# A change to a kernel

A Trainium2 kernel in Tile for eight cores. Each change is traced through the code before it is run; then its result is given, and at the end why.

## The inputs

From the reference program:

~~~python
D_MODEL = 1024
BATCH = 1
SEQ = 2048
DEPTH = 1
CHUNK = 64
PLE_DIM = 256
CONV_WIDTH = D_MODEL // 2
CONV_GROUPS = 8
CONV_K = 3
RWKV_WIDTH = D_MODEL - CONV_WIDTH
RWKV_HEAD = 64
RWKV_HEADS = RWKV_WIDTH // RWKV_HEAD
DECAY_LORA = 64
AICL_LORA = 64
GATE_LORA = 128
D_FF = 2816
FFN_CONV_K = 3
NORM_EPS = 1e-6
GN_EPS = 64e-5
RWKV_COLS = 3 * RWKV_WIDTH + DECAY_LORA + AICL_LORA + GATE_LORA
IN_COLS = 3 * CONV_WIDTH + RWKV_COLS
kernel_name = "hymba_shortconv_rwkv7_convffn_ple"
_drawn_inputs = setup_float32
def setup_float32(seed: int = 0) -> dict:
    key = jax.random.key(0)
    ks = jax.random.split(key, 32)
    n = lambda k, shape, scale: jax.random.normal(k, shape, jnp.float32) * scale
    gain = lambda k, shape: 1.0 + 0.02 * jax.random.normal(k, shape, jnp.float32)
    L = DEPTH
    return {
        "x": n(ks[0], (BATCH, SEQ, D_MODEL), 1.0),
        "p": n(ks[1], (DEPTH, BATCH, SEQ, PLE_DIM), 1.0),
        "mix_norm_g": gain(ks[2], (L, D_MODEL)),
        "w_in": n(ks[3], (L, D_MODEL, IN_COLS), D_MODEL ** -0.5),
        "conv_mix_w": n(ks[4], (L, CONV_K, CONV_WIDTH), CONV_K ** -0.5),
        "rwkv_mu": jax.random.uniform(ks[5], (L, RWKV_COLS), jnp.float32),
        "rwkv_w0": jax.random.uniform(ks[6], (L, RWKV_WIDTH), jnp.float32, -4.0, 1.0),
        "rwkv_w_up": n(ks[7], (L, DECAY_LORA, RWKV_WIDTH), 0.1 * DECAY_LORA ** -0.5),
        "rwkv_a0": n(ks[8], (L, RWKV_WIDTH), 0.5),
        "rwkv_a_up": n(ks[9], (L, AICL_LORA, RWKV_WIDTH), 0.5 * AICL_LORA ** -0.5),
        "rwkv_g_up": n(ks[10], (L, GATE_LORA, RWKV_WIDTH), GATE_LORA ** -0.5),
        "rwkv_k_k": 0.85 + n(ks[11], (L, RWKV_WIDTH), 0.05),
        "rwkv_k_a": 1.0 + n(ks[12], (L, RWKV_WIDTH), 0.05),
        "rwkv_r_k": n(ks[13], (L, RWKV_HEADS, RWKV_HEAD), 0.1),
        "rwkv_gn_w": gain(ks[14], (L, RWKV_WIDTH)),
        "rwkv_gn_b": n(ks[15], (L, RWKV_WIDTH), 0.02),
        "w_out": n(ks[16], (L, D_MODEL, D_MODEL), D_MODEL ** -0.5),
        "ffn_norm_g": gain(ks[17], (L, D_MODEL)),
        "ffn_w_up": n(ks[18], (L, D_MODEL, 2 * D_FF), D_MODEL ** -0.5),
        "ffn_conv_w": n(ks[19], (L, FFN_CONV_K, 2 * D_FF), FFN_CONV_K ** -0.5),
        "ffn_conv_b": n(ks[20], (L, 2 * D_FF), 0.02),
        "ffn_w_down": n(ks[21], (L, D_FF, D_MODEL), D_FF ** -0.5),
        "ple_w_proj": n(ks[22], (L, PLE_DIM, D_MODEL), PLE_DIM ** -0.5),
        "ple_norm_g": gain(ks[23], (L, D_MODEL)),
        "ple_gate_norm_g": gain(ks[24], (L, D_MODEL)),
        "ple_w_gate": n(ks[25], (L, D_MODEL, D_MODEL), D_MODEL ** -0.5),
        "final_norm_g": gain(ks[26], (D_MODEL,)),
    }
def setup_float32(seed=0):
    import zlib
    import numpy as np
    out = dict(_drawn_inputs(seed))
    spreads = {}
    factors = {'rwkv_w_up': 8.0,
     'rwkv_k_k': 7.025,
     'rwkv_k_a': 3.366,
     'rwkv_gn_w': 8.0,
     'rwkv_gn_b': 8.0,
     'ffn_norm_g': 4.933,
     'ffn_conv_b': 4.942,
     'ple_norm_g': 64.0,
     'ple_gate_norm_g': 64.0,
     'final_norm_g': 7.856}
    for name, (base, spread) in spreads.items():
        noise = np.random.default_rng([zlib.crc32(name.encode()), seed]).standard_normal(out[name].shape)
        drawn = base * np.exp(spread * noise) if base else spread * noise
        out[name] = __import__('jax').numpy.asarray(drawn.astype(out[name].dtype))
    for name, factor in factors.items():
        out[name] = (out[name] * factor).astype(out[name].dtype)
    return out
def setup_inputs():
    return {k: jnp.asarray(v).astype(jnp.bfloat16) for k, v in setup_float32(0).items()}
~~~

## The kernel

This version passes the check below. Parts that the changes do not touch are left out, as marked.

~~~python
import numpy as np
import concourse.bass as bass
import concourse.tile as tile
from concourse import mybir
from concourse.libnrt import ArmIdentity
from concourse.kernels.custom_comms.operand import get_peer_info
F32 = mybir.dt.float32
F16 = mybir.dt.float16
BF = mybir.dt.bfloat16
AF = mybir.ActivationFunctionType
OP = mybir.AluOpType
KAP = 0.5 * float(np.exp(-0.5))
EPS = 1e-6
GN_EPS = 64e-5
# ... lines 15 to 17 left out
def _consts():
    i = np.arange(128)
    ident = (i[:, None] == i[None, :]).astype(np.float32)
    q = i % 64
    t = np.arange(64)
    su = (t[None, :] > q[:, None]).astype(np.float32)
    iu = (t[None, :] >= q[:, None]).astype(np.float32)
    sl = (t[None, :] < q[:, None]).astype(np.float32)
    mask = np.concatenate([su, iu, su, iu], 1)
    mlow = sl
    blk = ((i[:, None] // 64) == (i[None, :] // 64)).astype(np.float32)
    cen = ident - blk / 64.0
    sel0 = ((i[:, None] < 64) & (i[None, :] == i[:, None])).astype(np.float32)
# ... lines 31 to 37 stand in the diff
    pa = {(a.node_id_4, a.logical): a.pa for a in arms}
    route, total = {}, set()
    for a in arms:
        me = a.logical % 8
        route[int(a)] = (me, get_peer_info(a.pa, pa[(a.node_id_4, a.logical - me)]))
    for a in arms:
        if a.logical % 8 == 0:
            mine = [route[int(b)] for b in arms if b.node_id_4 == a.node_id_4 and b.logical // 8 == a.logical // 8]
            total.add(sum(p.peer_dma_mask.bit_count() for m, p in mine if m))
    assert len(total) == 1
    return route, total.pop()
def kernel(tc, ins, outs):
    nc = tc.nc
    V, S, G, PE, SY = nc.vector, nc.scalar, nc.gpsimd, nc.tensor, nc.sync
# ... lines 52 to 57 left out
    cpool = tc.alloc_tile_pool(name="const", bufs=1)
    wpool = tc.alloc_tile_pool(name="wts", bufs=13)
    ppool = tc.alloc_tile_pool(name="pers", bufs=1)
    psum = tc.alloc_tile_pool(name="ps", bufs=4, space=bass.MemoryType.PSUM)
    psum2 = tc.alloc_tile_pool(name="ps2", bufs=2, space=bass.MemoryType.PSUM)
    psum3 = tc.alloc_tile_pool(name="ps3", bufs=2, space=bass.MemoryType.PSUM)
    def ps(dt=F32):
        if dt == F32:
            return psum.tile([128, 512], F32, name="ps", tag="ps")
        return psum.tile([128, 1024], dt, name="ps16", tag="ps")
    def pc2(dt=F32):
        return psum2.tile([128, 512 if dt == F32 else 1024], dt, name="pc", tag="pc")
    def pcv(dt=F32):
        return psum3.tile([128, 512 if dt == F32 else 1024], dt, name="pv", tag="pv")
    x_in, x_d = ins["x"], None
    rpool = tc.alloc_tile_pool(name="rwkv", bufs=1)
# ... lines 74 to 77 left out
    def warm_act(func, dep):
        n = dep.shape[0]
        S.activation(warm[0:n, 0:1], dep, func, scale=0.0, bias=one[0:n, :])
# ... lines 81 to 88 left out
    S.dma_start(out=g_mix[:], in_=ins["mix_norm_g"][0, :].partition_broadcast(128))
# ... lines 90 to 93 left out
    for tt in range(2):
        SY.dma_start(out=xt[:, tt, :], in_=x_in[0, bass.ds(row0 + tt * 128, 128), :])
    roff = SY.snap((pid * 256 + 2046) % 2048)
    SY.dma_start(out=xh[:], in_=x_in[0, bass.ds(roff, 2), :], cond=pid > 0, bounds_check="skip_entire_dma")
    cst = cpool.tile([128, cdat.shape[1]], F16, name="cst")
    S.dma_start(out=cst[:, 0:128], in_=cdram[:, 0:128])
    ident = cst[:, 0:128]
    mask = cst[:, 128:384]
    blk = cst[:, 384:512]
    cen = cst[:, 512:640]
    sel = [cst[:, 640:768], cst[:, 768:896]]
    ii = cst[:, 896:960]
# ... lines 106 to 111 stand in the diff
        t = (pool or cpool).tile([128, 1024], BF, name=name)
        (eng or S).dma_start(out=t[:], in_=ap.partition_broadcast(128))
        return t
    prow = rpool.tile([42, 128], BF, name="prow")
    specs = [("rwkv_mu", 14), ("rwkv_w0", 4), ("rwkv_a0", 4), ("rwkv_k_k", 4), ("rwkv_k_a", 4),
# ... lines 117 to 119 left out
    for nm, n in specs:
        G.dma_start(out=prow[r:r + n, :], in_=ins[nm][0, :].rearrange("(n p) -> n p", p=128))
        off[nm] = r
        r += n
    SY.dma_start(out=prow[r:r + 4, :], in_=ins["rwkv_r_k"][0].rearrange("h k -> (h k)").rearrange("(n p) -> n p", p=128))
    off["rk"] = r
    r += 4
    SY.dma_start(out=cst[:, 128:], in_=cdram[:, 128:])
    wup = cpool.tile([128, 512], BF, name="wup")
    aup = cpool.tile([128, 512], BF, name="aup")
    gup = cpool.tile([128, 512], BF, name="gup")
    frow = rpool.tile([88, 2, 128], BF, name="frow")
    crow = rpool.tile([12, 128], BF, name="crow")
    pt = ppool.tile([128, 2, 256], BF, name="pt")
# ... lines 134 to 139 stand in the diff
        G.dma_start(out=pt[:], in_=ins["p"][0, 0].rearrange("(t q) d -> q t d", q=128))
        G.dma_start(out=frow[0:88, 0, :], in_=ins["ffn_conv_w"][0, 0:2, :].rearrange("j c -> (j c)").rearrange("(n p) -> n p", p=128))
        G.dma_start(out=crow[:], in_=ins["conv_mix_w"][0].rearrange("j c -> (j c)").rearrange("(n p) -> n p", p=128))
        G.dma_start(out=frow[0:44, 1, :], in_=ins["ffn_conv_w"][0, 2, :].rearrange("(n p) -> n p", p=128))
        G.dma_start(out=frow[44:88, 1, :], in_=ins["ffn_conv_b"][0, :].rearrange("(n p) -> n p", p=128))
        return gbc("g_ple", ins["ple_norm_g"][0, :], eng=G), gbc("g_ffn", ins["ffn_norm_g"][0, :], eng=G)
    def wload(src, kk, pool=None, after=None):
        t = (pool or wpool).tile([128, 2048], BF, name="w", tag="w")
        if after is not None:
            G.tensor_copy(t[0:2, 0:1], after[:, 0:1])
        v = t[:].rearrange("p (k c) -> p k c", k=kk)
        SY.dma_start(out=v, in_=src)
# ... lines 152 to 156 left out
    wk = win(2048, 2)
    wr = win(1536, 2)
# ... lines 159 to 169 left out
    def rstd_of(ss, n, tag):
        ms = ppool.tile([128, n], F32, name="ms_" + tag)
        V.tensor_scalar(ms[:], ss, 1.0 / 1024.0, EPS, OP.mult, OP.add)
        rs = ppool.tile([128, n], F32, name="rs_" + tag)
        G.tensor_tensor(rs[:], ms[:], nh[:, 0:n], OP.pow)
        return rs
# ... lines 176 to 181 left out
    for tt in range(3):
# ... lines 183 to 188 left out
    for tt in range(3):
# ... lines 190 to 194 left out
        pt_ = ps(F16)
        for k in range(8):
            PE.transpose(pt_[:, k * n:(k + 1) * n], hrow[0:n, tt, k * 128:(k + 1) * 128], ident[0:n, 0:n])
        dst = hT[:, :, 2 + tt * 128:130 + tt * 128] if tt < 2 else hT[:, :, 0:2]
        sv = pt_[:, 0:8 * n].rearrange("p (k t) -> p k t", k=8)
        if tt == 0:
            S.copy(dst, sv)
# ... lines 202 to 214 stand in the diff
    PE.transpose(prt[:, 0:42], prow[:], identb[0:42, 0:42])
    par = cpool.tile([128, 64], F32, name="par")
    V.tensor_copy(par[:, 0:42], prt[:, 0:42])
    omu = cpool.tile([128, 14], F32, name="omu")
    V.tensor_scalar(omu[:], par[:, 0:14], -1.0, 1.0, OP.mult, OP.add)
    def pc(nm, i):
        return par[:, off[nm] + i:off[nm] + i + 1]
    hw0 = cpool.tile([128, 8], F32, name="hw0")
    V.tensor_scalar_mul(hw0[:], par[:, off["rwkv_w0"]:off["rwkv_w0"] + 8], 0.5)
    V.tensor_scalar_mul(hw0[:, 4:8], hw0[:, 4:8], -1.0)
# ... lines 225 to 232 stand in the diff
    blkr = rpool.tile([128, 4, 128], F16, name="blkr")
    cw = cpool.tile([128, 12], F32, name="cw")
    def late_consts():
        fp = ps(BF)
        PE.transpose(fp[:, 0:12], crow[:], identb[0:12, 0:12])
        V.tensor_copy(cw[:], fp[:, 0:12])
        for i in range(2):
            fp = ps(BF)
            PE.transpose(fp[:, 0:88], frow[:, i, :], identb[0:88, 0:88])
            V.tensor_copy(fpar[:, 88 * i:88 * i + 88], fp[:, 0:88])
        V.tensor_scalar_mul(fv[:, :, 22:44], fv[:, :, 22:44], ASC)
        for j in range(4):
            V.tensor_scalar_mul(blkr[:, j, :], blk, pc("rk", j))
    ET = mybir.EngineType
    order1 = tc.manual_schedule(engines={ET.PE, ET.Activation, ET.DVE, ET.Pool})
    order1.__enter__()
    def proj(w, n, pool=ps):
        p_ = pool()
        for ko in range(8):
            PE.matmul(p_[:, 0:258], lhsT=w[n // 2][:, ko, (n % 2) * 128:(n % 2) * 128 + 128], rhs=hT[:, ko, :], start=ko == 0, stop=ko == 7)
        return p_
    zs = rpool.tile([128, 14, 256], F16, name="zs")
    tmpz = tc.alloc_tile_pool(name="tmpz", bufs=3)
    dpool = tc.alloc_tile_pool(name="dtmp", bufs=2)
    def lerp(p_, m):
        t0 = tmpz.tile([128, 256], F16, name="t0")
        S.activation(t0[:], p_[:, 2:258], AF.Copy, scale=omu[:, m:m + 1])
        V.scalar_tensor_tensor(zs[:, m, :], p_[:, 1:257], par[:, m:m + 1], t0[:], OP.mult, OP.add)
    def v3(ap):
        return ap.rearrange("p (c t) -> p c t", c=4)
# ... lines 263 to 274 stand in the diff
    Bh = rpool.tile([128, 4, 256], BF, name="Bh", tag="Bh")
    Kh = rpool.tile([128, 4, 256], BF, name="Kh", tag="Kh")
    Bb = rpool.tile([128, 4, 256], F16, name="Bb", tag="Bb")
    Kb = rpool.tile([128, 4, 256], F16, name="Kb", tag="Kb")
    bon = rpool.tile([128, 4, 256], F16, name="bon", tag="bon")
    dcol = rpool.tile([128, 4, 4], F32, name="dcol")
    yT = rpool.tile([128, 8, 256], F16, name="yT")
    scr = rpool.tile([128, 4608], F32, name="scr", tag="rcv")
# ... lines 283 to 316 stand in the diff
    def prep_r(j):
        V.tensor_tensor(v3(AR[:, 0, j, :]), v3(kkr[:, j, :]), ep[:, j, :, 0:64], OP.mult)
        V.tensor_tensor(v3(AR[:, 1, j, :]), v3(zs[:, j, :]), ep[:, j, :, 1:65], OP.mult)
# ... lines 320 to 371 stand in the diff
    S.activation(tg[:], zs[:, 13, :], AF.Tanh, scale=0.5)
    vraw = [dpool.tile([128, 258], F16, name="vr%d" % n, bufs=1) for n in range(4)]
    for n in range(4):
        p_ = proj(wv, n)
        S.copy(vraw[n][:], p_[:, 0:258])
    def mix_v():
        for n in range(4):
            t0 = tmpz.tile([128, 256], F16, name="t0")
            V.tensor_scalar_mul(t0[:], vraw[n][:, 2:258], omu[:, 8 + n:9 + n])
            V.scalar_tensor_tensor(zs[:, 8 + n, :], vraw[n][:, 1:257], par[:, 8 + n:9 + n], t0[:], OP.mult, OP.add)
    later = []
    def conv_steps():
        for n in range(4):
            got = []
            for nm, w in (("cg", wc), ("cx", wx), ("cb", wb)):
                p_ = pcv()
# ... lines 388 to 407 stand in the diff
        for _ in range(n):
            if next(filler, 0) == 0:
                break
# ... lines 411 to 418 stand in the diff
        (S.copy if cnt[0] % 2 else V.tensor_copy)(dst, src)
    HALF = (((0, 0), (1, 1)), ((1, 0), (0, 1)))
    def pairs():
        for hp in HALF:
# ... lines 423 to 425 left out
    X0 = rpool.tile([128, 16, 128], F16, name="X0", tag="Xa")
    Vp = rpool.tile([128, 16, 128], F16, name="Vp")
    G.memset(Vp[:, :, 0:64], 0.0)
    Vt = Vp[:, :, 64:128]
    Bt = rpool.tile([128, 16, 64], F16, name="Bt", tag="tha")
    Kt = rpool.tile([128, 16, 64], F16, name="Kt", tag="nb")
    GM = rpool.tile([128, 16, 4, 64], F16, name="GM", tag="GM")
    PP = rpool.tile([128, 4, 16, 64], F16, name="PP", tag="PP")
    P = [PP[:, 0, :, :], PP[:, 1, :, :]]
    PT = [PP[:, 2, :, :], PP[:, 3, :, :]]
    TT = [rpool.tile([128, 16, 64], F16, name="TT%d" % i, tag="TT%d" % i) for i in range(2)]
# ... lines 437 to 457 left out
    def gram_out(jp, w, pe):
        for e in range(2):
            u0 = 8 * w + 4 * jp + e
            pv_ = pe[e][:].rearrange("p (u a t) -> p u a t", u=2, a=4)
            n = 4 * jp + 2 * w + e
            V.tensor_tensor(GM[:, u0:u0 + 3:2, 0::2, :], pv_[:, :, 0::2, :], m4(mask[:, 0:64]), OP.mult)
            S.copy(stg[:, n, :, :, :], pv_[:, :, 1::2, :])
            masks.append((u0, stg[:, n, :, :, :]))
    def tokmaj(srct, dst, dt, idn, ev):
        p_ = ps(dt)
        for w in range(2):
            for j in range(4):
                PE.transpose(p_[:, (4 * w + j) * 128:(4 * w + j + 1) * 128], srct[:, j, 128 * w:128 * w + 128], idn)
# ... lines 471 to 500 stand in the diff
            u = 8 * w + hd
# ... lines 502 to 521 stand in the diff
        PTc, PTn = PT[(lv - 1) % 2], PT[lv % 2]
        Tc, Tn = TT[(lv - 1) % 2], TT[lv % 2]
        def pt_of(sl, u):
            return GM[sl, u, 0, :] if lv == 1 else PTc[sl, u, :]
        pp = [ps(), ps()]
        for w, hd, c, sl in pairs():
# ... lines 528 to 546 stand in the diff
            tokmaj(Kb, Kt[:], F16, ident, S.copy)
        for w, hd, c, sl in pairs():
            u = 8 * w + hd
# ... lines 550 to 556 stand in the diff
    def rh_add(c4, lt, rt, last):
        sl = slice(64 * (c4 % 2), 64 * (c4 % 2) + 64)
        for hd in range(8):
            u = 8 * (c4 // 2) + hd
            PE.matmul(pr[c4][:, 64 * hd:64 * hd + 64], lhsT=lt[sl, u, :], rhs=rt[sl, u, :], start=False,
                      stop=last and hd == 7, skip_group_check=True)
    def rh_start(c4, pool):
        pr[c4] = pool()
        PE.matmul(pr[c4][:], lhsT=isum, rhs=dg[c4], start=True, stop=False, skip_group_check=True)
        rh_add(c4, Vp, Kt, False)
    rh_start(1, pcv)
    rh_start(2, pcv)
    X = rpool.tile([128, 16, 128], F16, name="X", tag="Pa")
    for g in range(2):
        px_ = [ps(), ps()]
        for hp in HALF:
            for i in range(4):
                for w, c in hp:
                    u = 8 * w + 4 * g + i
                    sl = slice(64 * c, 64 * c + 64)
# ... lines 577 to 587 stand in the diff
        PE.matmul(ov[:, :, 0:64], lhsT=isum[:, 0:64], rhs=dg[0][:, 4 * g:4 * g + 4, :], start=True, stop=False, skip_group_check=True)
        for i in range(4):
            hd = 4 * g + i
            PE.matmul(ov[:, i, 64:128], lhsT=Kt[0:64, hd, :], rhs=Vt[0:64, hd, :], start=False, stop=False, skip_group_check=True)
    for g in range(2):
# ... lines 593 to 596 left out
        ev(T[1][0:64, 4 * g:4 * g + 4, :].rearrange("p a b -> p (a b)"), pt1[g][0:64, :])
    for c4 in (1, 2, 3):
        if c4 == 3:
            rh_start(3, ps)
        rh_add(c4, X, Bt, True)
        ev(RH[:, c4 - 1, :, :].rearrange("p a b -> p (a b)"), pr[c4][:])
    for c4 in (2, 3):
        for g in range(2):
            p_ = ps()
            for i in range(4):
# ... lines 607 to 613 stand in the diff
        for i in range(4):
            hd = 4 * g + i
            for q in range(2):
                PE.matmul(p_[0:64, 128 * i + 64 * q:128 * i + 64 * q + 64], lhsT=T[3][:, hd, 64 * q:64 * q + 64],
                          rhs=RH[:, 2, hd, :], start=True, stop=True)
        ev(snd[:, 4 * g:4 * g + 4, :, :].rearrange("p a b c -> p (a b c)"), p_[0:64, :])
    order1.__exit__(None, None, None)
# ... lines 621 to 627 left out
    order2 = tc.manual_schedule(engines={ET.PE, ET.Activation, ET.DVE})
    order2.__enter__()
    pT = ppool.tile([128, 2, 2, 128], BF, name="pT")
    p_ = pcv(BF)
    for tt in range(2):
# ... lines 633 to 639 stand in the diff
        pf = [ps(), ps()]
        for e in range(2):
            for c in range(2):
                PE.matmul(pf[c][:].rearrange("p (h t) -> p h t", t=64)[:, e::2, :], lhsT=sel[e],
                          rhs=AR[:, 1, :, 128 * w + 64 * c:128 * w + 64 * c + 64], start=e == 0, stop=False, skip_group_check=True)
        for lt, gi in ((Vp, 3), (X, 1)):
            for hd in range(8):
                u = 8 * w + hd
                for c in range(2):
                    sl = slice(64 * c, 64 * c + 64)
                    PE.matmul(pf[c][:, 64 * hd:64 * hd + 64], lhsT=lt[sl, u, :], rhs=GM[sl, u, gi, :], start=False,
                              stop=lt is X and hd == 7, skip_group_check=True)
        for c in range(2):
            if w + c == 0:
                ev(FO[:, :, 0:64], pf[c][:].rearrange("p (h t) -> p h t", h=8))
            else:
                ev(F0[:, 2 * w + c - 1, :, :].rearrange("p a b -> p (a b)"), pf[c][:])
    for c4 in (1, 2, 3):
        p_ = ps()
        for hd in range(8):
            PE.matmul(p_[:, 64 * hd:64 * hd + 64], lhsT=T[c4][:, hd, :], rhs=F0[:, c4 - 1, hd, :], start=True, stop=True)
# ... lines 661 to 683 stand in the diff
        for g2_ in range(2):
            p_ = pc2()
            for i in range(4):
                hd = 4 * g2_ + i
                o_ = p_[0:64, 64 * i:64 * i + 64]
                PE.matmul(o_, lhsT=rv[:, r_, hd, 1, :], rhs=ident[0:64, 0:64], start=True, stop=r_ == 0)
                if r_ > 0:
                    PE.matmul(o_, lhsT=rv[:, r_, hd, 0, :], rhs=Mall[:, r_, hd, :], start=False, stop=True)
# ... lines 692 to 700 stand in the diff
    for hd in range(8):
        G.tensor_copy(MI[64:128, hd, :], ii[64:128, :])
    V.tensor_copy(MI[0:64, :, :], Mall[:, bass.ds(pid_v, 1), :, :].rearrange("p o a b -> p (o a) b"))
    pO, lnv = [], []
    for jj in range(2):
        p_ = pc2()
        pO.append(p_)
        for q in range(2):
# ... lines 709 to 737 stand in the diff
    def halves(i):
        return slice(512 * i, 512 * i + 512)
    def rstd2(pr, tag):
        ssd = ppool.tile([128, 1], F32, name="sd_" + tag)
        V.tensor_tensor(ssd[:], pr[:, 0:1], pr[:, 1:2], OP.add)
        return rstd_of(ssd[:], 1, tag)
    pr1 = ppool.tile([128, 2, 2], F32, name="pr1")
    hT2 = ppool.tile([128, 8, 258], F16, name="hT2")
    hr1 = rpool.tile([128, 2, 1024], F16, name="hr1", tag="GM")
    def norm_transpose(tt, xs, rs, g, hr, hT_):
        pt_ = [pc2(F16), pc2(F16)]
        for hh in range(2):
# ... lines 750 to 759 left out
        for hh in range(2):
            S.activation(junk[:, halves(hh)], po[tt][hh][:], AF.Square, accum_out=pr1[:, tt, hh:hh + 1])
    def copy_x1(tt):
        for hh in range(2):
            (S.copy if hh else V.tensor_copy)(x1[:, tt, halves(hh)], po[tt][hh][:])
    e_ = ppool.tile([128, 2, 1024], F16, name="e_", tag="xt")
    ssp = ppool.tile([128, 4], F32, name="ssp")
    ssq = ppool.tile([128, 2], F32, name="ssq")
    def ple_mm(tt):
        got = []
        for hh in range(2):
            p_ = pcv()
            for k in range(2):
                PE.matmul(p_[:], lhsT=pT[:, tt, k, :], rhs=wppv[:, k, 512 * hh:512 * hh + 512], start=k == 0, stop=k == 1)
            got.append(p_)
        return got
    def ple_out(tt, got):
        for hh in range(2):
            S.activation(junk[:, 0:512], got[hh][:], AF.Square, accum_out=ssp[:, 2 * tt + hh:2 * tt + hh + 1])
            V.tensor_tensor(e_[:, tt, 512 * hh:512 * hh + 512], got[hh][:], g_ple[:, 512 * hh:512 * hh + 512], OP.mult)
# ... lines 780 to 782 left out
    pp_ = ple_mm(0)
    norm_transpose(1, [po[1][0][:], po[1][1][:]], rs1, g_ffn, hr1, hT2[:, :, 130:258])
    with tc.collective(replica_groups=grp, shared_outs=[hal[:, 1:9, :]], sems=1) as cc:
        inc = cc.remote_dma_broadcast_einops(hal[:, 1:9, :], hr1[126:128, 1, :], remote_sem=cc.sems[0], repeat="R p f -> S p R f")
# ... lines 787 to 800 stand in the diff
    fpool = tc.alloc_tile_pool(name="ffn", bufs=1, reuse_waits="tile")
    w2pool = tc.alloc_tile_pool(name="wts2", bufs=11, reuse_waits="tile")
    tpool = tc.alloc_tile_pool(name="ftmp", bufs=3, reuse_waits="tile")
# ... lines 804 to 819 stand in the diff
    def up_post(p_, n):
        cvt = tpool.tile([128, 256], F32, name="cvt")
        S.activation(cvt[:], p_[:, 2:258], AF.Identity, scale=fv[:, 2, n:n + 1], bias=fv[:, 3, n:n + 1])
        V.scalar_tensor_tensor(cvt[:], p_[:, 1:257], fv[:, 1, n:n + 1], cvt[:], OP.mult, OP.add)
        V.scalar_tensor_tensor(cvt[:], p_[:, 0:256], fv[:, 0, n:n + 1], cvt[:], OP.mult, OP.add)
        return cvt
    def glu(n, gt, vl):
        sl_ = tpool.tile([128, 256], F16, name="sl_")
        S.activation(sl_[:], gt[:], AF.Silu)
        G.tensor_tensor(act[:, n, :], sl_[:], vl[:], OP.mult)
    for ch in range(11):
        w1 = wload(w_u[:, :, 256 * ch:256 * ch + 256], 8)
        w2 = wload(w_u[:, :, 2816 + 256 * ch:2816 + 256 * ch + 256], 8)
        if ch == 0:
# ... lines 834 to 846 stand in the diff
            for i, w in enumerate((w1, w2)):
                p_ = early[2 * q + i] if ch == 0 else pany()
                up_mm(w, 128 * q, p_, 0, 2 if ch == 0 else 258)
                tiles.append(up_post(p_, 22 * i + n))
            glu(n, *tiles)
    w_d = ins["ffn_w_down"][0].rearrange("(ko p) c -> p ko c", p=128)
    wd = [wload(w_d[:, 2 * i:2 * i + 2, :], 2, w2pool, hm) for i in range(11)]
    w_g = ins["ple_w_gate"][0].rearrange("(ko p) c -> p ko c", p=128)
    wg = [wload(w_g[:, 2 * i:2 * i + 2, :], 2) for i in range(4)]
    hT3 = fpool.tile([128, 2, 8, 128], BF, name="hT3")
# ... lines 857 to 870 left out
        for hh in range(2):
# ... lines 872 to 880 left out
        for hh in range(2):
# ... lines 882 to 886 left out
        p_ = pc2() if tt else ps()
# ... lines 888 to 905 left out
        SY.dma_start(out=outv[:, 0:1, tt, :], in_=ob[:, tt:tt + 1, :], cond=pid < 1, bounds_check="skip_entire_dma")
# ... lines 907 to 933 left out
    for hh in range(2):
# ... lines 935 to 948 left out
~~~

## The check

Each version is built for the chip and then run in the instruction-level simulator with its race detector on. The run must end, and the outputs must be finite and agree with the reference within bounds. A version can fail by a data race, a semaphore race, a deadlock, NaN or inf, wrong values, a read of memory that it has not written, or a refusal by the build. The simulator fills memory that was never written with NaN and refuses most reads of bytes that still belong to an earlier tile. Tile gives a tile its slot at its first write; tiles of one tag take their slots in the order in which the code first writes them, while other ready work may be reordered; a deadlock over slots is found when the kernel is built.

## Change 1, to the kernel above

~~~diff
--- before.py
+++ after.py
@@ -31,7 +31,10 @@
     sel1 = ((i[:, None] >= 64) & (i[None, :] == i[:, None] - 64)).astype(np.float32)
     ii = (q[:, None] == t[None, :]).astype(np.float32)
     low = ((i[:, None] >= 64) & (i[:, None] == i[None, :])).astype(np.float32)
-    return np.concatenate([ident, mask, blk, cen, sel0, sel1, ii, low, mlow, sel0 + sel1], 1).astype(np.float16)
+    col = np.arange(130)
+    cums = ((i[:, None] // 64 == col[None, :] // 65) & (q[:, None] < col[None, :] % 65)).astype(np.float32)
+    pair = 2.0 * (i[:, None] // 64 == np.arange(2)[None, :])
+    return np.concatenate([ident, mask, blk, cen, sel0, sel1, ii, low, mlow, sel0 + sel1, cums, 0 * blk + 1, pair], 1).astype(np.float16)
 ARMS = 512
 def _to_rank0():
     arms = [ArmIdentity(k, n=ARMS) for k in range(ARMS)]
@@ -106,6 +109,9 @@
     low = cst[:, 960:1088]
     mlow = cst[:, 1088:1152]
     isum = cst[:, 1152:1280]
+    cums = cst[:, 1280:1410]
+    onem = cst[:, 1410:1538]
+    pair = cst[:, 1538:1540]
     def rpt(ap, n):
         return ap.rearrange("p (o f) -> p o f", o=1).broadcast_to([ap.shape[0], n, ap.shape[1]])
     def gbc(name, ap, pool=None, eng=None):
@@ -134,6 +140,7 @@
     V.memset(wup[64:128, :], 0.0)
     V.memset(aup[0:64, :], 0.0)
     SY.dma_start(out=wup[0:64, :], in_=ins["rwkv_w_up"][0])
+    SY.dma_start(out=wup[64:65, :], in_=ins["rwkv_w0"][0:1, :])
     SY.dma_start(out=aup[64:128, :], in_=ins["rwkv_a_up"][0])
     def late_loads():
         G.dma_start(out=gup[:], in_=ins["rwkv_g_up"][0])
@@ -202,13 +209,8 @@
         else:
             V.tensor_copy(dst, sv)
     g_ple, g_ffn = late_loads()
-    bln = cpool.tile([128, 3], F32, name="bln")
-    SC = 2.0 ** 40
-    V.memset(bln[:, 0:1], 1e-30 * SC)
-    V.memset(bln[:, 1:2], 40 * float(np.log(2.0)))
-    V.memset(bln[:, 2:3], GN_EPS)
-    ones = cpool.tile([128, 64], F32, name="ones")
-    V.memset(ones[:], 1.0)
+    bln = cpool.tile([128, 1], F32, name="bln")
+    V.memset(bln[:], GN_EPS)
     prt = ps(BF)
     identb = cpool.tile([128, 128], BF, name="identb")
     V.tensor_copy(identb[:], ident)
@@ -225,8 +227,6 @@
     hka = cpool.tile([128, 8], F32, name="hka")
     V.tensor_scalar_mul(hka[:, 0:4], par[:, off["rwkv_k_a"]:off["rwkv_k_a"] + 4], -0.5)
     V.tensor_scalar(hka[:, 4:8], hka[:, 0:4], 1.0, None, OP.add)
-    blk2 = cpool.tile([128, 128], F16, name="blk2")
-    V.tensor_scalar_mul(blk2[:], blk, 2.0)
     fpar = cpool.tile([128, 176], F32, name="fpar")
     ASC = 1.0 / 64.0
     fv = fpar[:].rearrange("p (j n) -> p j n", n=44)
@@ -263,12 +263,17 @@
     tw = rpool.tile([128, 256], F16, name="tw", tag="tw")
     tg = rpool.tile([128, 256], F16, name="tg")
     sg = rpool.tile([128, 256], F16, name="sg")
-    thw = rpool.tile([128, 4, 256], F32, name="thw", tag="Pa")
+    thw = rpool.tile([128, 2, 512], F16, name="thw", tag="Pa")
     tha = rpool.tile([128, 4, 256], F16, name="tha", tag="tha")
-    cum = rpool.tile([128, 4, 4, 65], F32, name="cum", tag="PTb")
     kkr = rpool.tile([128, 4, 256], F16, name="kkr", tag="kkr")
     sq = rpool.tile([128, 4, 256], BF, name="sq", tag="ec")
-    r2 = rpool.tile([128, 4, 256], F32, name="r2", tag="Pb")
+    rc = rpool.tile([128, 16], F32, name="rc")
+    rhi = rpool.tile([128, 16], BF, name="rhi")
+    Tall = rpool.tile([128, 3, 8, 128], F16, name="Tall", tag="PTa")
+    T = {}
+    for c in (1, 2, 3):
+        T[c] = Tall[:, c - 1, :, :]
+        G.tensor_copy(T[c][64:128, :, :], low[64:128, :].rearrange("p (o t) -> p o t", o=1).broadcast_to([64, 8, 128]))
     k2 = rpool.tile([128, 4, 256], F16, name="k2")
     nb = rpool.tile([128, 4, 256], F16, name="nb", tag="nb")
     AR = rpool.tile([128, 2, 4, 256], BF, name="AR", tag="AR")
@@ -283,34 +288,43 @@
     ep = scr[:, 0:1040].rearrange("p (j c t) -> p j c t", j=4, c=4)
     em = scr[:, 1040:2064].rearrange("p (j c t) -> p j c t", j=4, c=4)
     stg = scr[:, 2064:4112].rearrange("p (n u a t) -> p n u a t", n=8, u=2, a=2)
-    V.memset(cum[:, :, :, 0:1], 0.0)
-    def scan(j):
-        for c in range(4):
-            V.tensor_tensor_scan(cum[:, j, c, 1:65], ones[:], thw[:, j, 64 * c:64 * c + 64], 0.0, OP.add, OP.add)
+    V.memset(tw[64:128, :], 1.0)
+    def cumsum(j):
+        p_ = pc2()
+        for w in range(2):
+            o_ = p_[:, 130 * w:130 * w + 130]
+            PE.matmul(o_, lhsT=onem, rhs=cums, start=True, stop=False)
+            PE.matmul(o_, lhsT=thw[:, w, 128 * j:128 * j + 128], rhs=cums, start=False, stop=True)
+        return p_[:, 0:260].rearrange("p (c t) -> p c t", c=4)
+    def expand(o_, tt, h):
+        for e in range(2):
+            PE.matmul(o_[64 * e:64 * e + 64, :], lhsT=rhi[:, 8 * tt + h + e:8 * tt + h + e + 1].broadcast_to([128, 64]), rhs=identb[:],
+                      start=True, stop=True)
     def key(j):
         V.tensor_scalar_mul(kkr[:, j, :], zs[:, 4 + j, :], pc("rwkv_k_k", j))
         V.tensor_tensor(sq[:, j, :], kkr[:, j, :], kkr[:, j, :], OP.mult)
-    def lora(jj, pool):
-        pw, pa = pool(), pool()
+    def decay_in():
+        for w in range(2):
+            p_ = pc2()
+            PE.matmul(p_[:], lhsT=tw[:, 128 * w:128 * w + 128], rhs=wup[:], start=True, stop=True)
+            S.activation(thw[:, w, :], p_[:], AF.Tanh, scale=0.5)
+    def a_in(jj):
+        p_ = pcv()
         for q in range(2):
             j = 2 * jj + q
-            PE.matmul(pw[:, 256 * q:256 * q + 256], lhsT=wup[:, 128 * j:128 * j + 128], rhs=tw[:], start=True, stop=True)
-            PE.matmul(pa[:, 256 * q:256 * q + 256], lhsT=aup[:, 128 * j:128 * j + 128], rhs=zs[:, 12, :], start=True, stop=True)
-        return pw, pa
-    def decay(jj, pw):
-        for q in range(2):
-            j = 2 * jj + q
-            S.activation(thw[:, j, :], pw[:, 256 * q:256 * q + 256], AF.Tanh, scale=0.5, bias=hw0[:, j:j + 1])
+            PE.matmul(p_[:, 256 * q:256 * q + 256], lhsT=aup[:, 128 * j:128 * j + 128], rhs=zs[:, 12, :], start=True, stop=True)
+        return p_
     def gatea(jj, pa):
         for q in range(2):
             j = 2 * jj + q
             S.activation(tha[:, j, :], pa[:, 256 * q:256 * q + 256], AF.Tanh, scale=-0.5, bias=hw0[:, 4 + j:5 + j])
     def decays(j):
-        S.activation(ep[:, j, :, :], cum[:, j, :, :], AF.Exp, scale=-KAP)
-        S.activation(em[:, j, :, :], cum[:, j, :, 1:65], AF.Exp, scale=KAP)
+        p_ = cumsum(j)
+        S.activation(ep[:, j, :, :], p_, AF.Exp, scale=-KAP)
+        S.activation(em[:, j, :, :], p_[:, :, 1:65], AF.Exp, scale=KAP)
     def prep_a(j):
         f_ = dpool.tile([128, 256], F16, name="f_")
-        V.tensor_scalar(f_[:], tha[:, j, :], hka[:, j:j + 1], hka[:, 4 + j:5 + j], OP.mult, OP.add)
+        S.activation(f_[:], tha[:, j, :], AF.Identity, scale=hka[:, j:j + 1], bias=hka[:, 4 + j:5 + j])
         G.tensor_tensor(k2[:, j, :], f_[:], zs[:, 4 + j, :], OP.mult)
         G.tensor_tensor(v3(Kh[:, j, :]), v3(k2[:, j, :]), em[:, j, :, :], OP.mult)
         G.tensor_copy(dcol[:, j, :], ep[:, j, :, 64])
@@ -320,52 +334,54 @@
     def prep_b(j):
         a_ = dpool.tile([128, 256], F16, name="a_", tag="a_")
         V.scalar_tensor_tensor(a_[:], tha[:, j, :], 1.0, kkr[:, j, :], OP.subtract, OP.mult)
-        V.scalar_tensor_tensor(nb[:, j, :], r2[:, j, :], 5e23, a_[:], OP.min, OP.mult)
+        V.tensor_tensor(nb[:, j, :], r2[j // 2][:, 256 * (j % 2):256 * (j % 2) + 256], a_[:], OP.mult)
         V.tensor_tensor(v3(Bh[:, j, :]), v3(nb[:, j, :]), em[:, j, :, :], OP.mult)
     lerp(proj(wl, 0), 12)
-    S.activation(tw[:], zs[:, 12, :], AF.Tanh)
+    S.activation(tw[0:64, :], zs[0:64, 12, :], AF.Tanh)
     lerp(proj(wl, 1), 13)
-    for n in range(2):
-        p_ = proj(wk, n)
-        l_ = lora(n, (pc2, pcv)[n])
-        lerp(p_, 4 + n)
-        key(n)
-        decay(n, l_[0])
-        gatea(n, l_[1])
+    p_ = proj(wk, 0)
+    decay_in()
+    pa = [a_in(0), a_in(1)]
+    lerp(p_, 4)
+    key(0)
+    lerp(proj(wk, 1), 5)
+    key(1)
+    decays(0)
+    decays(1)
+    gatea(0, pa[0])
     lerp(proj(wk, 2), 6)
     key(2)
     lerp(proj(wk, 3), 7)
     key(3)
-    pss = []
-    for jj in range(2):
-        p_ = pc2()
-        PE.matmul(p_[:], lhsT=blk2[:], rhs=sq[:, 2 * jj:2 * jj + 2, :], start=True, stop=True)
-        pss.append(p_)
-    r2j = [r2[:, 2 * jj:2 * jj + 2, :].rearrange("p a b -> p (a b)") for jj in range(2)]
-    scan(0)
-    scan(1)
-    decays(0)
-    decays(1)
     prep_a(0)
     prep_a(1)
     lerp(proj(wr, 0), 0)
+    psq = pcv()
+    for j in range(4):
+        for tt in range(2):
+            PE.matmul(psq[:, 8 * tt + 2 * j:8 * tt + 2 * j + 2], lhsT=sq[:, j, 128 * tt:128 * tt + 128], rhs=pair, start=True, stop=True)
+    V.reciprocal(rc[:], psq[:, 0:16])
+    V.tensor_scalar_min(rhi[:], rc[:], 5e23)
+    prep_r(0)
     lerp(proj(wr, 1), 1)
-    for jj in range(2):
-        S.activation(r2j[jj], pss[jj][:], AF.Ln, scale=SC, bias=bln[:, 0:1])
-    scan(2)
-    scan(3)
-    S.activation(r2j[0], r2j[0], AF.Exp, scale=-1.0, bias=bln[:, 1:2])
-    prep_r(0)
-    prep_r(1)
+    r2 = [None] * 2
+    def inv_norm(jj):
+        r2[jj] = pcv()
+        for q in range(2):
+            for tt in range(2):
+                expand(r2[jj][:, 256 * q + 128 * tt:256 * q + 128 * tt + 128], tt, 4 * jj + 2 * q)
+    inv_norm(0)
+    gatea(1, pa[1])
     decays(2)
     decays(3)
-    S.activation(r2j[1], r2j[1], AF.Exp, scale=-1.0, bias=bln[:, 1:2])
+    prep_b(0)
+    prep_r(1)
+    prep_b(1)
+    lerp(proj(wr, 2), 2)
+    lerp(proj(wr, 3), 3)
+    inv_norm(1)
     prep_a(2)
     prep_a(3)
-    lerp(proj(wr, 2), 2)
-    lerp(proj(wr, 3), 3)
-    prep_b(0)
-    prep_b(1)
     for j in (2, 3):
         prep_r(j)
         prep_b(j)
@@ -388,20 +404,21 @@
                 for ko in range(8):
                     PE.matmul(p_[:, 0:258], lhsT=w[n // 2][:, ko, (n % 2) * 128:(n % 2) * 128 + 128], rhs=hT[:, ko, :], start=ko == 0, stop=ko == 7)
                     if ko == 7:
-                        t = dpool.tile([128, 258], F16, name=nm)
+                        t = dpool.tile([128, 258], F16, name=nm, bufs=3)
                         S.copy(t[:], p_[:, 0:258])
                         got.append(t)
                     yield 1
             def finish(n=n, got=got):
                 cg, cx, cb = got
-                V.tensor_tensor(cx[:], cx[:], cg[:], OP.mult)
-                cv = dpool.tile([128, 256], F16, name="cv", tag="a_")
-                V.tensor_scalar_mul(cv[:], cx[:, 2:258], cw[:, 8 + n:8 + n + 1])
+                E = V if n == 3 else G
+                E.tensor_tensor(cx[:], cx[:], cg[:], OP.mult)
+                cv = dpool.tile([128, 256], F16, name="cv")
+                E.tensor_scalar_mul(cv[:], cx[:, 2:258], cw[:, 8 + n:8 + n + 1])
                 for sh in (1, 0):
-                    cs_ = dpool.tile([128, 256], F16, name="cs", tag="f_")
-                    V.tensor_scalar_mul(cs_[:], cx[:, sh:sh + 256], cw[:, 4 * sh + n:4 * sh + n + 1])
-                    V.tensor_tensor(cv[:], cv[:], cs_[:], OP.add)
-                V.tensor_tensor(yT[:, n, :], cb[:, 2:258], cv[:], OP.mult)
+                    cs_ = dpool.tile([128, 256], F16, name="cs")
+                    E.tensor_scalar_mul(cs_[:], cx[:, sh:sh + 256], cw[:, 4 * sh + n:4 * sh + n + 1])
+                    E.tensor_tensor(cv[:], cv[:], cs_[:], OP.add)
+                E.tensor_tensor(yT[:, n, :], cb[:, 2:258], cv[:], OP.mult)
             later.append(finish)
     filler = conv_steps()
     def fill(n):
@@ -411,8 +428,6 @@
     def flush():
         while later:
             later.pop(0)()
-    fill(24)
-    late_consts()
     cnt = [0]
     def ev(dst, src):
         cnt[0] += 1
@@ -471,30 +486,43 @@
         ev(dst, p_[:].rearrange("p (u k) -> p u k", k=64))
     ga = gram(0, 0)
     gb = gram(0, 1)
-    mix_v()
+    fill(24)
     gram_out(0, 0, ga)
     gram_out(0, 1, gb)
-    fill(16)
     ga = gram(1, 0)
     gb = gram(1, 1)
     gram_out(1, 0, ga)
     gram_out(1, 1, gb)
     for e in range(2):
         V.tensor_tensor(P[0][:, e::2, :], pl[e][:].rearrange("p (u t) -> p u t", t=64), rpt(mlow, 8), OP.mult)
+    for w in range(2):
+        V.tensor_tensor(TT[0][:, 8 * w:8 * w + 8, :], GM[:, 8 * w:8 * w + 8, 0, :], ii.rearrange("p (o t) -> p o t", o=1).broadcast_to([128, 8, 64]), OP.add)
+    fill(24)
+    tokmaj(AR[:, 0, :, :], X0[:, :, 0:64], BF, identb[:], S.copy)
+    mix_v()
+    late_consts()
     for j in range(4):
         ec_ = dpool.tile([128, 4, 64], F32, name="ec_", tag="dc")
         G.tensor_tensor(ec_[:], em[:, j, :, :], dcol[:, j, :].rearrange("p (c o) -> p c o", o=1).broadcast_to([128, 4, 64]), OP.mult)
         G.tensor_tensor(v3(Bb[:, j, :]), v3(nb[:, j, :]), ec_[:], OP.mult)
         G.tensor_tensor(v3(Kb[:, j, :]), v3(k2[:, j, :]), ec_[:], OP.mult)
+    dgt = [rpool.tile([128, 2, 8, 64], F16, name="dg0", tag="kkr"), rpool.tile([128, 2, 8, 64], F16, name="dg1", tag="ec")]
+    dg = [dgt[c4 // 2][:, c4 % 2, :, :] for c4 in range(4)]
+    for c4 in range(4):
+        G.tensor_tensor(dg[c4].rearrange("p (j e) k -> p j (e k)", e=2),
+                        ident.rearrange("p (o t) -> p o t", o=1).broadcast_to([128, 4, 128]),
+                        dcol[:, :, c4:c4 + 1].broadcast_to([128, 4, 128]), OP.mult)
     for n, (u0, sv) in enumerate(masks):
         G.tensor_tensor(GM[:, u0:u0 + 3:2, 1::2, :], sv, m4(mask[:, 64:128]), OP.mult)
-    tokmaj(AR[:, 0, :, :], X0[:, :, 0:64], BF, identb[:], S.copy)
-    for w in range(2):
-        p_ = ps()
-        for j in range(4):
-            PE.matmul(p_[:, 128 * j:128 * j + 128], lhsT=zs[:, 8 + j, 128 * w:128 * w + 128], rhs=cen, start=True, stop=True)
-        S.copy(Vt[:, 8 * w:8 * w + 8, :], p_[:].rearrange("p (u k) -> p u k", k=64))
-    fill(8)
+    for j in range(4):
+        G.tensor_tensor(bon[:, j, :], zs[:, j, :], k2[:, j, :], OP.mult)
+    flush()
+    def vtok():
+        for w in range(2):
+            p_ = ps()
+            for j in range(4):
+                PE.matmul(p_[:, 128 * j:128 * j + 128], lhsT=zs[:, 8 + j, 128 * w:128 * w + 128], rhs=cen, start=True, stop=True)
+            S.copy(Vt[:, 8 * w:8 * w + 8, :], p_[:].rearrange("p (u k) -> p u k", k=64))
     def akv():
         pu = [ps(), ps()]
         for w, hd, c, sl in pairs():
@@ -502,20 +530,10 @@
             PE.matmul(pu[w][sl, 64 * hd:64 * hd + 64], lhsT=GM[sl, u, 2, :], rhs=Vt[sl, u, :], start=True, stop=True)
         for w in range(2):
             S.copy(X0[:, 8 * w:8 * w + 8, 64:128], pu[w][:].rearrange("p (u k) -> p u k", k=64))
-    dgt = [rpool.tile([128, 2, 8, 64], F16, name="dg0", tag="kkr"), rpool.tile([128, 2, 8, 64], F16, name="dg1", tag="ec")]
-    dg = [dgt[c4 // 2][:, c4 % 2, :, :] for c4 in range(4)]
-    for c4 in range(4):
-        G.tensor_tensor(dg[c4].rearrange("p (j e) k -> p j (e k)", e=2),
-                        ident.rearrange("p (o t) -> p o t", o=1).broadcast_to([128, 4, 128]),
-                        dcol[:, :, c4:c4 + 1].broadcast_to([128, 4, 128]), OP.mult)
-    for j in range(4):
-        G.tensor_tensor(bon[:, j, :], zs[:, j, :], k2[:, j, :], OP.mult)
     def fl(t, w):
         return t[:, 8 * w:8 * w + 8, :].rearrange("p a b -> p (a b)")
-    iib = ii.rearrange("p (o t) -> p o t", o=1).broadcast_to([128, 8, 64])
     pT_ = [pc2(), pc2()]
     for w in range(2):
-        V.tensor_tensor(TT[0][:, 8 * w:8 * w + 8, :], GM[:, 8 * w:8 * w + 8, 0, :], iib, OP.add)
         PE.matmul(pT_[w][:], lhsT=ident, rhs=fl(TT[0], w), start=True, stop=False, skip_group_check=True)
     for lv in range(1, 6):
         Pc, Pn = P[(lv - 1) % 2], P[lv % 2]
@@ -528,19 +546,19 @@
             u = 8 * w + hd
             PE.matmul(pp[w][sl, 64 * hd:64 * hd + 64], lhsT=pt_of(sl, u), rhs=Pc[sl, u, :], start=True, stop=True)
         for w in range(2):
-            ev(fl(Pn, w), pp[w][:])
+            (V.tensor_copy if w else S.copy)(fl(Pn, w), pp[w][:])
         if lv < 5:
             pq = [ps(), ps()]
             for w, hd, c, sl in pairs():
                 u = 8 * w + hd
                 PE.matmul(pq[w][sl, 64 * hd:64 * hd + 64], lhsT=Pc[sl, u, :], rhs=pt_of(sl, u), start=True, stop=True)
             for w in range(2):
-                ev(fl(PTn, w), pq[w][:])
+                (V.tensor_copy if w else S.copy)(fl(PTn, w), pq[w][:])
         if lv == 1:
+            vtok()
+        if lv == 2:
             akv()
             V.tensor_scalar(sg[:], tg[:], 0.5, 0.5, OP.mult, OP.add)
-        if lv == 2:
-            flush()
         if lv == 3:
             tokmaj(Bb, Bt[:], F16, ident, S.copy)
         if lv == 4:
@@ -550,7 +568,7 @@
             PE.matmul(pT_[w][sl, 64 * hd:64 * hd + 64], lhsT=Pn[sl, u, :], rhs=Tc[sl, u, :], start=False, stop=lv == 5,
                       skip_group_check=True)
         for w in range(2):
-            ev(fl(Tn, w), pT_[w][:])
+            (V.tensor_copy if w else S.copy)(fl(Tn, w), pT_[w][:])
     Tf = TT[1]
     RH = rpool.tile([128, 3, 8, 64], F16, name="RH", tag="PTb")
     pr = {}
@@ -577,11 +595,6 @@
                     PE.matmul(px_[w][sl, 128 * i:128 * i + 128], lhsT=Tf[sl, u, :], rhs=X0[sl, u, :], start=True, stop=True)
         for w in range(2):
             ev(X[:, 8 * w + 4 * g:8 * w + 4 * g + 4, :].rearrange("p a b -> p (a b)"), px_[w][:])
-    Tall = rpool.tile([128, 3, 8, 128], F16, name="Tall", tag="PTa")
-    T = {}
-    for c in (1, 2, 3):
-        T[c] = Tall[:, c - 1, :, :]
-        G.tensor_copy(T[c][64:128, :, :], low[64:128, :].rearrange("p (o t) -> p o t", o=1).broadcast_to([64, 8, 128]))
     pt1 = [pc2(), pc2()]
     for g in range(2):
         ov = pt1[g][0:64, :].rearrange("p (h f) -> p h f", h=4)
@@ -607,7 +620,6 @@
                 hd = 4 * g + i
                 PE.matmul(p_[0:64, 128 * i:128 * i + 128], lhsT=RH[:, c4 - 2, hd, :], rhs=T[c4 - 1][:, hd, :], start=True, stop=True)
             ev(T[c4][0:64, 4 * g:4 * g + 4, :].rearrange("p a b -> p (a b)"), p_[0:64, :])
-        fill(4)
     snd = rpool.tile([64, 8, 2, 64], F16, name="snd", tag="Bh")
     for g in range(2):
         p_ = ps()
@@ -633,7 +645,6 @@
         for k in range(2):
             PE.transpose(p_[:, (2 * tt + k) * 128:(2 * tt + k + 1) * 128], pt[:, tt, 128 * k:128 * k + 128], identb[:])
     S.copy(pT[:].rearrange("p a b c -> p (a b c)"), p_[:, 0:512])
-    fill(16)
     FO = rpool.tile([128, 8, 256], F16, name="FO", tag="Xa")
     F0 = rpool.tile([128, 3, 8, 64], F16, name="F0", tag="Pb")
     for w in range(2):
@@ -661,23 +672,25 @@
         ev(FO[:, :, 64 * c4:64 * c4 + 64], p_[:].rearrange("p (h t) -> p h t", h=8))
     g1 = rpool.tile([128, 4, 256], F16, name="g1", tag="Bb")
     g2 = rpool.tile([128, 4, 256], F16, name="g2", tag="Kb")
-    for j in range(4):
+    def gate_bonus(j):
         p_ = ps()
         PE.matmul(p_[:, 0:256], lhsT=gup[:, 128 * j:128 * j + 128], rhs=sg[:], start=True, stop=True)
         PE.matmul(p_[:, 256:512], lhsT=blkr[:, j, :], rhs=bon[:, j, :], start=True, stop=True)
+        return p_
+    def gate_out(j, p_):
         b_ = dpool.tile([128, 256], F16, name="b_", tag="a_")
         V.tensor_tensor(b_[:], p_[:, 256:512], zs[:, 8 + j, :], OP.mult)
         V.scalar_tensor_tensor(g2[:, j, :], b_[:], pc("rwkv_gn_b", j), p_[:, 0:256], OP.add, OP.mult)
         S.activation(g1[:, j, :], p_[:, 0:256], AF.Copy, scale=pc("rwkv_gn_w", j))
-    flush()
     po = [[None] * 2 for _ in range(2)]
-    def po_start(tt):
-        for hh in range(2):
+    def po_start(tt, hs=(0, 1)):
+        for hh in hs:
             po[tt][hh] = ps()
             PE.matmul(po[tt][hh][:], lhsT=identb[:], rhs=xt[:, tt, 512 * hh:512 * hh + 512], start=True, stop=False)
             for k in range(4):
                 PE.matmul(po[tt][hh][:], lhsT=yT[:, k, 128 * tt:128 * tt + 128], rhs=wo[k // 2][:, k % 2, 512 * hh:512 * hh + 512],
                           start=False, stop=False)
+    gp = [gate_bonus(j) for j in range(4)]
     Mall = rpool.tile([64, 8, 8, 64], F16, name="Mall", tag="PP")
     V.memset(Mall[:, 0, :, :], 0.0)
     for r_ in range(7):
@@ -692,9 +705,9 @@
             dst = Mall[:, r_ + 1, 4 * g2_:4 * g2_ + 4, :].rearrange("p a b -> p (a b)")
             (S.copy if g2_ else V.tensor_copy)(dst, p_[0:64, 0:256])
         fill(4)
-        if r_ == 3:
-            flush()
-    warm_act(AF.Ln, Mall[0:64, 5, 0, 0:1])
+        if r_ < 4:
+            gate_out(r_, gp[r_])
+    warm_act(AF.Sqrt, Mall[0:64, 5, 0, 0:1])
     fill(200)
     flush()
     MI = rpool.tile([128, 8, 64], F16, name="MI", tag="TT0")
@@ -709,29 +722,31 @@
             for e in range(2):
                 hd = 4 * jj + 2 * q + e
                 PE.matmul(p_[64 * e:64 * e + 64, 256 * q:256 * q + 256], lhsT=MI[:, hd, :], rhs=FO[:, hd, :], start=True, stop=True)
-    og = []
-    pv_ = []
     ogt = rpool.tile([128, 2, 512], F32, name="ogt", tag="Pa")
-    lnt = rpool.tile([128, 2, 512], F32, name="lnt", tag="Pb")
+    pvc = pcv()
     for jj in range(2):
         osq = dpool.tile([128, 512], BF, name="osq", tag="dc")
         S.activation(osq[:], pO[jj][:], AF.Square)
-        pv = pcv()
-        PE.matmul(pv[:], lhsT=blk, rhs=osq[:], start=True, stop=True)
-        pv_.append(pv)
-        o_ = ogt[:, jj, :]
-        V.tensor_tensor(o_, pO[jj][:], g1[:, 2 * jj:2 * jj + 2, :].rearrange("p a b -> p (a b)"), OP.mult)
-        og.append(o_)
+        for q in range(2):
+            for tt in range(2):
+                PE.matmul(pvc[:, 8 * tt + 4 * jj + 2 * q:8 * tt + 4 * jj + 2 * q + 2], lhsT=osq[:, 256 * q + 128 * tt:256 * q + 128 * tt + 128],
+                          rhs=pair, start=True, stop=True)
+        V.tensor_tensor(ogt[:, jj, :], pO[jj][:], g1[:, 2 * jj:2 * jj + 2, :].rearrange("p a b -> p (a b)"), OP.mult)
+    S.activation(rc[:], pvc[:, 0:16], AF.Sqrt, scale=1.0 / 128.0, bias=bln[:, 0:1])
+    po_start(1, (0,))
+    V.reciprocal(rhi[:], rc[:])
     for jj in range(2):
-        S.activation(lnt[:, jj, :], pv_[jj][:], AF.Ln, scale=1.0 / 64.0, bias=bln[:, 2:3])
-    for jj in range(2):
-        S.activation(lnt[:, jj, :], lnt[:, jj, :], AF.Exp, scale=-0.5)
-        V.tensor_tensor(og[jj], og[jj], lnt[:, jj, :], OP.mult)
+        p_ = (pcv, ps)[jj]()
+        for q in range(2):
+            for tt in range(2):
+                expand(p_[:, 256 * q + 128 * tt:256 * q + 128 * tt + 128], tt, 4 * jj + 2 * q)
+        on = dpool.tile([128, 512], F16, name="on")
+        V.tensor_tensor(on[:], ogt[:, jj, :], p_[:], OP.mult)
         gg2 = g2[:, 2 * jj:2 * jj + 2, :].rearrange("p a b -> p (a b)")
-        V.tensor_tensor(yT[:, 4 + 2 * jj:6 + 2 * jj, :].rearrange("p a b -> p (a b)"), og[jj], gg2, OP.add)
-    po_start(1)
+        V.tensor_tensor(yT[:, 4 + 2 * jj:6 + 2 * jj, :].rearrange("p a b -> p (a b)"), on[:], gg2, OP.add)
+    po_start(1, (1,))
     po_start(0)
-    warm_act(AF.Silu, lnt[:, 1, 0:1])
+    warm_act(AF.Silu, rc[:, 0:1])
     x1 = ppool.tile([128, 2, 1024], F32, name="x1")
     hal = rpool.tile([2, 9, 1024], F16, name="hal", tag="rcv")
     G.memset(hal[:, 0, :], 0.0)
@@ -787,14 +802,11 @@
         cc.wait_inc(cc.sems[0], inc, acquire=[hal[:, 1:9, :]])
     rs0 = rstd2(pr1[:, 0, :], "f0")
     norm_transpose(0, [po[0][0][:], po[0][1][:]], rs0, g_ffn, hr1, hT2[:, :, 2:130])
+    copy_x1(1)
+    copy_x1(0)
     ple_out(0, pp_)
-    copy_x1(1)
-    pp_ = ple_mm(1)
     hm = ppool.tile([2, 1024], F16, name="hm")
-    order2.__exit__(None, None, None)
     V.tensor_copy(hm[:], hal[:, bass.ds(pid_v, 1), :].rearrange("p o f -> p (o f)"))
-    copy_x1(0)
-    ple_out(1, pp_)
     dpool.release()
     tmpz.release()
     rpool.release()
@@ -804,16 +816,17 @@
     g_gate = gbc("g_gate", ins["ple_gate_norm_g"][0, :], fpool, G)
     g_fin = gbc("g_fin", ins["final_norm_g"][:], fpool, G)
     hr2 = fpool.tile([128, 2, 1024], BF, name="hr2")
-    sspv = ssp[:].rearrange("p (a b) -> p a b", b=2)
-    V.tensor_tensor(ssq[:], sspv[:, :, 0], sspv[:, :, 1], OP.add)
-    rse = rstd_of(ssq[:], 2, "ple")
-    for tt in range(2):
-        V.tensor_scalar(e_[:, tt, :], e_[:, tt, :], rse[:, tt:tt + 1], 0.5, OP.mult, OP.mult)
+    def ple_end():
+        sspv = ssp[:].rearrange("p (a b) -> p a b", b=2)
+        V.tensor_tensor(ssq[:], sspv[:, :, 0], sspv[:, :, 1], OP.add)
+        rse = rstd_of(ssq[:], 2, "ple")
+        for tt in range(2):
+            V.tensor_scalar(e_[:, tt, :], e_[:, tt, :], rse[:, tt:tt + 1], 0.5, OP.mult, OP.mult)
     act = fpool.tile([128, 22, 256], F16, name="act")
     cyc = [0]
     def pany():
         cyc[0] += 1
-        return ((ps, pc2, ps, pcv) if ch < 10 else (ps, pcv))[cyc[0] % (4 if ch < 10 else 2)]()
+        return ((ps, pc2, ps, pcv) if ch < 10 else (ps, pcv, ps))[cyc[0] % (4 if ch < 10 else 3)]()
     def up_mm(w, base, p_, c0, c1):
         for ko in range(8):
             PE.matmul(p_[:, c0:c1], lhsT=w[:, ko, base:base + 128], rhs=hT2[:, ko, c0:c1], start=ko == 0, stop=ko == 7)
@@ -834,13 +847,17 @@
             early = []
             for q in range(2):
                 for w in (w1, w2):
-                    p_ = pany()
+                    p_ = (pc2 if q == 0 else ps)()
                     up_mm(w, 128 * q, p_, 2, 258)
                     early.append(p_)
-            p_ = pcv(F16)
+            p_ = ps(F16)
             for k in range(8):
                 PE.transpose(p_[:, 2 * k:2 * k + 2], hm[:, 128 * k:128 * k + 128], ident[0:2, 0:2])
             V.tensor_copy(hT2[:, :, 0:2], p_[:, 0:16].rearrange("p (a b) -> p a b", a=8))
+            pp_ = ple_mm(1)
+            ple_out(1, pp_)
+            ple_end()
+            order2.__exit__(None, None, None)
         for q in range(2):
             n = 2 * ch + q
             tiles = []
~~~

### Trace

1. Hunks in order.
   - `_consts` gains `cums` (130), ones (128) and `pair` (2), with views `cst[:, 1280:1540]`.
   - `wup[64:65]` receives `rwkv_w0`.
   - `bln` shrinks; `ones`, `blk2`, `cum` and the SBUF `r2` go.
   - `thw` becomes token-major F16, tag `Pa`; `rc` and `rhi` are new; `Tall` moves early.
   - The scan becomes matmuls in pc2. The norm inverse becomes `psq`/`expand` in pcv.
   - The prep order changes. Conv tiles get `bufs=3`, and `finish` moves to Pool for n<3.
   - Fills, `late_consts`, `dg`, `bon`, `TT[0]` and `akv` move; `vtok` is new.
   - `gate_bonus` and `gate_out` are split. Group norm uses Sqrt and reciprocal.
   - `ple_mm(1)`, `ple_out(1)` and the exit of `order2` move into `ch == 0`.

2. Constant widths: 128+256+128+128+128+128+64+128+64+128 = 1280, then 1410, 1538, 1540. The views agree, and `SY.dma_start(out=cst[:, 128:], ...)` covers the new columns.

3. Does the decay keep its value? `V.memset(wup[64:128, :], 0.0)` precedes the write of row 64, so Tile orders the two. `V.memset(tw[64:128, :], 1.0)` meets w0 in row 64 and zeros in rows 65 to 127. The product is the projection plus w0, and Tanh at scale 0.5 equals the former `hw0` bias. `tw[0:64]` and `tw[64:128]` are both written before `decay_in`.

4. `cumsum(j)`: the old scan added 1 + thw per step, with column 0 zero. For w=0, column 0 has no `q < 0`, so it gives 0; column 64 sums 64 rows; column 65 opens the next chunk at 0. `onem` gives the count t and `thw` the sum. For w=1 the output is 130:260, and `(c t)` with 65 per chunk matches `ep`. The second `start=True` clears bits over the bank but not data, which the Trainium skill's PSUM page states. The first group is already complete, so nothing is lost. All 260 columns are written. F16 `thw` loses little over 64 terms, and `ep` and `em` use the same sum.

5. `psq`: columns 8·tt+2j run through 0,2,4,6 and 8..14, two wide, so all 16 are written. `pair` holds 2.0, giving 2·ss as `blk2` did. `rc` is its reciprocal, and the minimum 5e23 moves to `rhi`. A zero norm would make an inf in `rc`, but random projected keys make that implausible.

6. `expand`: column 8·tt+h+e with h=4jj+2q is head 2j+e. `lhsT` repeats one column 64 times, and the identity picks token t for rows 64e to 64e+63. First trip: jj=0, q=0, tt=0 writes 0:128. Last trip of a call: 384:512. M=64 at partition 64 is a legal column tile, and K is 128. `prep_b` then has one PSUM and one SBUF input, which the Vector engine may take. The bf16 inverse carries about 0.2 to 0.4 percent, comparable with the bf16 `Bh`.

7. pcv slots with two banks: `pa[0]` and `pa[1]` fill both. `gatea(0, pa[0])` precedes `psq`, which takes that bank. `reciprocal` frees it for `r2[0]`. Could `inv_norm(0)` wait instead on `pa[1]`? `gatea(1, pa[1])` stands later in the code, but the ACT instructions before it need only matmuls that precede `inv_norm(0)`; no cycle forms either way. `prep_b(1)` ends `r2[0]`, and `r2[1]` takes a bank freed earlier. pc2: `decay_in` and each `decays` read their tile at once.

8. Data order in prep: `gatea(0)` and `decays(0..1)` precede `prep_a(0..1)`; `gatea(1)` and `decays(2..3)` precede `prep_a(2..3)`. `prep_r(0)` follows `lerp(proj(wr, 0), 0)`, and `prep_r(1)` follows wr 1. No read goes ahead of its write.

9. Conv fills: `finish` n is appended only at the step after its 24th. The first `fill(24)` appends nothing; the second appends finish 0. The `flush()` after `bon` runs it, after `late_consts` wrote `cw`. Seven `fill(4)` give 28 steps: n=2 whole and four of n=3. Tiles of n=3 are the fourth of their tags and need n=0's slots, which finish 0 has freed. `fill(200)` ends the generator, and `flush()` runs finishes 1 to 3 before `po_start`. Pool touches only SBUF here.

10. The first `fill(24)` runs with `ga`, `gb` and `pl` live. Their banks are in lines left out. The old `fill(16)` needed a pcv bank while `pl` was live; whether `ga` and `gb` take any pcv cannot be read here.

11. `TT[0]` reads GM index 0 after all four `gram_out`. `dg` takes tags `kkr` and `ec` after `prep_b` and `psq` last read them. `vtok` at lv 1 writes `Vt` before `akv` at lv 2, after `mix_v`. In the level loop `pp` and `pq` are evacuated before the next `ps`. `T[c][64:128]` is filled early on Pool from `low`; `PTa` shows no other user in the printed code.

12. `gp` holds all four `ps` banks. The r_ loop uses pc2 and pcv only, and `gate_out` frees one per trip for r_=0..3. `po_start` comes afterwards.

13. Group norm: `pvc` columns 8tt+4jj+2q cover 0 to 15. Scale 1/128 on 2·ss gives the variance; Sqrt plus `bln`, then `reciprocal`, gives the factor. `ps` order: po[1][0], the jj=1 expand, po[1][1], po[0][0], po[0][1]. The fifth needs the expand's bank, which `on` has read already.

14. The tail: early tiles are two pc2 and two `ps`, after `norm_transpose(0)` and `copy_x1` freed theirs. `ps(F16)` is the third of four. `ple_mm(1)` needs both pcv banks, freed by `ple_out(0)`. The `hm` copy precedes `rpool.release()`.

15. `ple_out(1)` now runs after `rpool.release()` and writes `junk`, whose pool is in lines left out. `g_ple` is in cpool; `e_`, `ssp` and `pT` are in ppool. The visible names are safe; `junk` stays open.

16. Space: added bytes are about 520 + 96 + 1024 + 1024 + 2048 + 1548 = 6260 per partition. Dropped are about 1088 (`PTb`), 1024 (`Pb`) and 512. Growth is near 3.6 KB, and the total cannot be formed.

17. Weighing: no printed line yields a fault. The riskiest new access is `r2[0]` in PSUM across a full pcv pool, closed by `V.reciprocal(rc[:], psq[:, 0:16])` freeing its bank. Residual risk lies in `junk`, the banks of `gram` and total space. The forecast is a pass.

Verdict before the run: it passes the check (chance of passing: 74 in 100).

### Result

The version was refused by the build.

~~~text
ValueError: Not accumulating in float32! This might be a precision bug. Fix or silence `with nc.allow_low_precision(reason=...):`
~~~

## Trying a fix

The message is raised while the kernel is being built and prints neither a line nor a tile. It objects to a result that is not kept in float32. Among the printed lines that the change adds, the likely one is `V.reciprocal(rhi[:], rc[:])` in the group norm: `rhi` is declared `BF`. The other new reciprocal, `V.reciprocal(rc[:], psq[:, 0:16])`, writes the `F32` tile `rc`, and bf16 is made there only by `tensor_scalar_min`. The matmul sums go to F32 PSUM, the `accum_out` tiles `ssp` and `pr1` are F32, and narrow outputs of plain elementwise instructions already stood in the accepted kernel. The repair has to compute the reciprocal in float32 and round once for `expand`. Doing it in place in `rc` needs no tile: the Sqrt result has no other reader. No second printed reciprocal writes a narrow tile.

~~~diff
--- before.py
+++ after.py
@@ -735,5 +735,6 @@
     S.activation(rc[:], pvc[:, 0:16], AF.Sqrt, scale=1.0 / 128.0, bias=bln[:, 0:1])
     po_start(1, (0,))
-    V.reciprocal(rhi[:], rc[:])
+    V.reciprocal(rc[:], rc[:])
+    V.tensor_copy(rhi[:], rc[:])
     for jj in range(2):
         p_ = (pcv, ps)[jj]()
~~~

The reciprocal then has a float32 output, and a plain copy rounds it to the same `rhi`. Both stand on the Vector engine before `expand` reads `rhi`, and Tile orders them after the Sqrt. `warm_act` reads `rc` later with scale 0.0, where any finite value serves. No bytes are added. The refusal hid everything behind it: banks during the first `fill(24)`, `junk` after `rpool.release()`, total space, and the bf16 rounding. These outweigh the risk of the patch. Chance of passing: 66 in 100.

The patched version passed the check.

The build now accepts the kernel, and the whole check passes; the patched version was not run on a chip. The patch meets the dtype rule, but `expand` still reads a bfloat16 inverse, so no precision is gained and only the refusal goes. It adds one Vector instruction. "the Sqrt result has no other reader" is false: `warm_act(AF.Silu, rc[:, 0:1])` reads `rc` too, harmlessly at scale 0.0. No other printed reciprocal needs mending.

## Why change 1 failed

The rule is the builder's: outside `nc.allow_low_precision`, which the message itself names, a Vector reciprocal with a bfloat16 output is refused, even where it sums nothing across elements. It comes from the refusal together with the passing run of the patched version. Before the change the group norm used Ln and Exp on ScalarE with the F32 tile `lnt`, so no printed line asked for a narrow reciprocal. The Trainium skill's Vector engine page gives FP32 internal compute.

On a chip. The build refuses this version, so no program exists and nothing reaches a chip.

The trace in hindsight. The gap is in step 13. Its arithmetic holds, but it covers the group-norm reciprocal with the words "then `reciprocal`, gives the factor", and checks columns, scale and banks but not the output dtype.

The declarations of `rc` (F32) and `rhi` (BF) stand next to each other in the diff. The earlier pair of lines keeps its reciprocal in F32 and narrows with `tensor_scalar_min`. That contrast marked the tail as the one printed place where a reciprocal writes a narrow tile, though nothing printed before the run says that the builder refuses one.

Step 6 did notice that the key-norm inverse is bfloat16, but weighed it only as a loss of accuracy; that one is narrowed by `tensor_scalar_min` and was not refused. Step 17 then named `r2[0]` as the riskiest access and left the builder's dtype check out of its residual risks. Its statement that no printed line yields a fault was false, since the refused line is printed in the diff. The risks that it did list, `junk`, the banks of `gram` and total space, raised nothing in the run of the patched version.

To carry over. When a change adds a Vector `reciprocal`, check the dtype of its output tile: here the builder refused a bfloat16 output, while an F32 result followed by a narrowing copy passed. The message also offers `nc.allow_low_precision` for a narrow result that is meant; that way was not tried here.
